# A change to a kernel

A Trainium2 kernel in raw Bass. Each change is traced through the code before it is run; then its result is given, and at the end why.

## The inputs

From the reference program:

~~~python
D_MODEL = 1024
BATCH = 1
SEQ = 256
DEPTH = 2
GRID_W = 64
CTX_LEN = 256
N_MIXERS = 2
N_A_LAYERS = (DEPTH + 1) // 2
N_B_LAYERS = DEPTH // 2
D_FF = 2816
N_MOD = 9
EPS = 1e-6
ROPE_BASE = 10000.0
Q_BLOCK = 128
NEG_INF = -1e30
A_HEADS = 8
A_HEAD_DIM = 64
A_V_DIM = 2 * A_HEAD_DIM
A_QKV_COLS = 3 * A_HEADS * A_V_DIM
A_WIDTH = A_HEADS * A_V_DIM
B_Q_HEADS = 16
B_KV_HEADS = 4
B_HEAD_DIM = 64
B_GROUP = B_Q_HEADS // B_KV_HEADS
B_QKV_COLS = (B_Q_HEADS + 2 * B_KV_HEADS) * B_HEAD_DIM
B_WIDTH = B_Q_HEADS * B_HEAD_DIM
WINDOW = 128
BAND_BLOCK = 128
DEPTH_2 = 1
N_HEADS_DIL = 6
N_HEADS_MOBA = 6
N_HEADS_MEM = 4
N_HEADS_MIX = N_HEADS_DIL + N_HEADS_MOBA + N_HEADS_MEM
HEAD_DIM = D_MODEL // N_HEADS_MIX
W_DIL = N_HEADS_DIL * HEAD_DIM
W_MOBA = N_HEADS_MOBA * HEAD_DIM
W_MEM = N_HEADS_MEM * HEAD_DIM
MIX_WIDTH = W_DIL + W_MOBA + W_MEM
IN_WIDTH = 3 * W_DIL + 3 * W_MOBA + W_MEM
DIL_CONFIGS = ((128, 1), (512, 4), (2048, 16))
MOBA_BLOCK = 256
MOBA_TOPK = 3
def setup_inputs(seed=0):
    out = dict(first_inputs(seed))
    for name, value in second_inputs(seed + 1).items():
        if name != "x":
            out[name + "_2"] = value
    return out
def setup_inputs(seed=0):
    import zlib
    import numpy as np
    out = dict(_drawn_inputs(seed))
    spreads = {}
    factors = {'a_q_gain': 2.822,
     'a_k_gain': 2.705,
     'b_q_gain': 7.103,
     'b_k_gain': 7.031,
     'b_sink': 8.0,
     'qg_dil_2': 5.651,
     'kg_dil_2': 5.344,
     'qg_moba_2': 5.583,
     'kg_moba_2': 5.316,
     'qg_mem_2': 4.609,
     'kg_mem_2': 4.853,
     'g_memtok_2': 3.481,
     'og_dil_2': 15.614,
     'og_moba_2': 15.169,
     'og_mem_2': 20.372,
     'g_ffn_2': 11.875}
    for name, (base, spread) in spreads.items():
        noise = np.random.default_rng([zlib.crc32(name.encode()), seed]).standard_normal(out[name].shape)
        drawn = base * np.exp(spread * noise) if base else spread * noise
        out[name] = jnp.asarray(drawn.astype(out[name].dtype))
    for name, factor in factors.items():
        out[name] = (out[name] * factor).astype(out[name].dtype)
    return out
~~~

## The kernel

This version passes the check below. Parts that the changes do not touch are left out, as marked.

~~~python
from contextlib import ExitStack
import concourse.bass as bass
from concourse import mybir
F32 = mybir.dt.float32
F32R = mybir.dt.float32r
F16 = mybir.dt.float16
U32 = mybir.dt.uint32
ACT = mybir.ActivationFunctionType
ALU = mybir.AluOpType
AX_X = mybir.AxisListType.X
P = 128
D = 1024
# ... lines 13 to 17 left out
R = 4
AHEAD = 3
HEAD = 64
# ... lines 21 to 32 left out
BATCH = {host: START_BATCHES + n for n, (host, _) in enumerate(ADA_HOST)}
BATCH_MAX = 10
SIDE_ADDS = 4 * ADA_TILES
C_AT = 2 * (BATCH_MAX - 1)
EXPERT_CHUNKS = 128
TOPK = 16
HALF_TURN = [(p + 16) % 32 for p in range(32)]
PEER_ROWS = 16
TOKENS_PER_GROUP = 4
ROUTE_CHUNKS = 44
# ... lines 43 to 48 stand in the diff
SMALL = {}
_at = 0
for _name, _n in (("a_q", 1), ("a_k", 1), ("a_sub", 1), ("b_q", 1), ("b_k", 1), ("dil_q", 1), ("dil_k", 1),
                  ("moba_q", 1), ("moba_k", 1), ("mem_q", 1), ("mem_k", 1), ("g_mix", KC), ("g_mem", KC),
                  ("og", KC), ("g_ffn", KC), ("one", 1), ("pick", 2 * KC - 1), ("sink", 16), ("lam", 4 * HEAD), ("c", 2 * KC),
                  ("ada_b", 2 * ADA_CHUNKS)):
    SMALL[_name] = (_at, _n)
    _at += _n
N_SMALL = _at
def stream_plan():
    at, first = 0, {}
    for name, n in (("ada0", ADA_TILES * ADA_PART[0]), ("wi0", 2 * FC), ("wo0", KC * WO_T), ("qkv_a", 24),
# ... lines 61 to 65 left out
        first[name] = at
        at += n
    return first, at
FIRST, N_TILES = stream_plan()
def hosted_groups():
    at, got = len(ADA_ORDER), {}
# ... lines 72 to 78 left out
def ring_plan():
    at, first = 0, {}
    for name, n in (("wi0", 2 * FC), ("wo0", KC * WO_T), ("qkv_a", 24),
# ... lines 82 to 86 left out
        first[name] = at
        at += n
    return first, at
# ... lines 90 to 98 left out
def program(nc, w_stream, x_in, mem_in, small_in, const_in, rope_in, fan_in, mask_in, bias_in, sub_in, gelu_dram, out):
    with ExitStack() as ctx:
        def sb(name, shape, at, dt=F32):
            return nc.alloc_sbuf_tensor_at(name, shape, dt, offset=at)
        def sem(name):
            return ctx.enter_context(nc.semaphore(name))
        KB = 1024
# ... lines 106 to 109 left out
        X = sb("X", [P, HALVES, KC, NT], base + 48 * KB)
# ... lines 111 to 123 left out
        bias = sb("bias", [P, 12, 2, NT], arena + 24 * KB)
# ... lines 125 to 131 left out
        S = sb("S", [P, 2, PEER_ROWS, P], arena + 8 * KB)
# ... lines 133 to 141 left out
        sel = sb("sel", [P, 2, 2, P], arena + 60 * KB)
        gate_tok = sb("gate_tok", [P, 2, P], arena + 62 * KB)
# ... lines 144 to 157 left out
        ident, ones, ones_head, rot = (consts[:, n, :] for n in range(4))
# ... lines 159 to 164 left out
        mem = sb("mem", [P, KC, NT], scratch + 27 * KB + 128)
        dens = sb("dens", [P, KC, 4, 2], scratch + 35 * KB + 128)
        o_sums = sb("o_sums", [P, KC, 4], scratch + 35 * KB + 384)
        o_root = sb("o_root", [P, KC, 4], scratch + 35 * KB + 512)
        row_pick = sb("row_pick", [P, 2 * BATCH_MAX - 1 + STRIP], scratch + 35 * KB + 640)
        G = sb("G", [P, P, NT], gates_at)
        peer_at = gates_at + 128 * KB
        idx_T = sb("idx_T", [P, 4, NT], peer_at)
# ... lines 173 to 178 stand in the diff
        gelu_in = sb("gelu_in", [P, R, NT], base + 60 * KB)
        pw = sb("pw", [P, 2, NT], peer_at + 2 * KB)
        pw_hi = sb("pw_hi", [P, 2, NT], peer_at + 4 * KB, F32R)
        pw_lo = sb("pw_lo", [P, 2, NT], peer_at + 6 * KB, F32R)
        zeros = sb("zeros", [P, 512], peer_at + 12 * KB)
        ident_kept = sb("ident_kept", [P, P], peer_at + 14 * KB)
        sums_tok = sb("sums_tok", [P, 2, D], base)
        bank = [ctx.enter_context(nc.psum_tensor(f"bank{n}", [P, 512], F32)) for n in range(8)]
# ... lines 187 to 197 left out
        tile_used = sem("tile_used")
# ... lines 199 to 235 left out
        def of(stage, name):
            key = f"{stage}_{name}"
            if key not in stage_sems:
                stage_sems[key] = sem(key)
            return stage_sems[key]
# ... lines 241 to 253 left out
        def modulated(layer, shift, scale):
            return (lambda c, half: mod_col(layer, scale, c, half)), (lambda c, half: mod_col(layer, shift, c, half))
# ... lines 256 to 260 left out
        for name, halves, groups, src, (scale, shift), summed in (
# ... lines 262 to 271 left out
            NORMS[name] = dict(halves=halves, groups=groups, src=src, scale=scale, shift=shift, summed=summed,
# ... lines 273 to 288 left out
        def piece_count(u, m, half=None):
            at = sum(len(pieces(n)) for n in range(u))
            return at + 1 + max(k for k, (row, hv) in enumerate(pieces(u)) if row == m and half in (None, hv, *hv))
# ... lines 292 to 370 left out
        STRIPS = {"wi0": bank[4], "pair_a": bank[5], "wi1": bank[4], "wi2": bank[4]}
# ... lines 372 to 384 left out
        def wi_steps(engine, f, step, unrolled=False):
# ... lines 386 to 390 left out
            elif n > 1:
                with engine.Fori(1, n) as i:
# ... lines 393 to 397 left out
            if rest < last:
                with engine.Fori(rest, last) as i:
# ... lines 400 to 420 left out
        def _(sp):
            for to, src in ((small[:, :], small_in), (consts[:, :, :], const_in)):
                sp.dma_start(to, src).then_inc(in_loaded, 16)
# ... lines 424 to 426 left out
            def fetch(to, n):
                return sp.dma_start(to, w_stream[bass.ds(n, 1)].rearrange("o p n -> p (o n)"))
            def load_tile(stage, at, i=0):
                if isinstance(i, int):
# ... lines 431 to 433 left out
                if not isinstance(i, int):
# ... lines 435 to 444 left out
            def load_side(f, j, half):
                groups = HOSTED[f"wi{f}"]
                added = SIDE_ADDS * groups_before(f) + SIDE_ADDS // 2 * half
                if isinstance(j, int) and j == 0 and half == 0:
                    sp.wait_ge(hl_ready, norm_done(("pre0", "post0", "pre1")[f]))
                if not (isinstance(j, int) and added + SIDE_ADDS * j == 0):
# ... lines 451 to 460 left out
            for n, g in enumerate(ADA_ORDER):
# ... lines 462 to 498 left out
        def _(act):
            chain = [0]
            def link(ins):
                chain[0] += 1
                ins.then_inc(act_chain, 1)
                act.wait_ge(act_chain, chain[0])
# ... lines 505 to 528 left out
            def norm_by_halves(name, split_next, between):
# ... lines 530 to 535 left out
                def high(step):
                    half, c = step // KC, step % KC
                    act.wait_ge(z_ready, n["chunk_at"] + step + 1)
                    nc.scalar.activation(H[:, half, 0, c, :], z_buf(c)[:, half_cols("LC"[half])], ACT.Identity,
                                         bias=n["shift"](c, half), scale=n["scale"](c, half)).then_inc(hh_ready, 1)
# ... lines 541 to 555 left out
            def norm(name, before={}):
                n = NORMS[name]
                hv = n["halves"]
                def high(c):
# ... lines 560 to 564 left out
                    else:
                        for b in range(len(hv)):
                            half = "LC".index(hv[b])
                            ins = nc.scalar.activation(H[:, half, 0, c, :], z_buf(c)[:, b * NT:(b + 1) * NT], ACT.Identity,
                                                       bias=n["shift"](c, half), scale=n["scale"](c, half))
# ... lines 570 to 582 left out
                else:
                    at = 0
                    for g, (chunks, size) in enumerate(n["groups"]):
                        for c in chunks:
# ... lines 587 to 589 left out
                            nc.scalar.activation(cols(stage_sq[:, at % 2, :], hv), n["src"](c), ACT.Square,
                                                 scale=size ** -0.5).then_inc(sq_ready, 1)
# ... lines 592 to 603 left out
            def squares(update, m, halves):
# ... lines 605 to 607 left out
                src = X[:, :, m, :] if halves == "LC" else X[:, "LC".index(halves), m, :]
                to = squares_of(m)[:, half_cols(halves)]
                nc.scalar.activation(to.rearrange("p (a n) -> p a n", a=2) if halves == "LC" else to, src, ACT.Square,
                                     scale=D ** -0.5).then_inc(x_sq_ready, 1)
# ... lines 612 to 617 left out
            def ffn(f, halves, update):
                w = width(halves)
                t0, t1 = RING[f"wi{f}"], RING[f"wo{f}"]
                if f == 0:
                    act.wait_ge(mem_loaded, 16)
                    ins = nc.scalar.activation(mem_squares[:, :, :], mem[:, :, :], ACT.Square, scale=D ** -0.5)
                    ins.then_inc(mem_sq, 1)
                link(nc.scalar.activation(tiny[:, 8:9], tiny[:, 0:1], ACT.Silu))
                def chunks(i, side, done):
# ... lines 627 to 638 left out
                    if f == 0 and isinstance(i, int) and i == 0:
                        act.wait_ge(mem_sums, 1)
                        nc.scalar.activation(mem_rs[:, :], bank[6][:, 0:NT], ACT.Sqrt, bias=tiny[:, 0:1]
                                             ).then_inc(mem_root, 1)
                        link(nc.scalar.activation(tiny[:, 8:9], tiny[:, 0:1], ACT.Silu))
# ... lines 644 to 647 left out
            def project(stage, early=None):
# ... lines 649 to 659 left out
                for k, t in enumerate(tiles):
# ... lines 661 to 663 left out
                    if early and k == len(tiles) - 1:
                        early(0)
# ... lines 666 to 674 left out
                    if t["kind"] == "n":
# ... lines 676 to 678 left out
                        nc.scalar.activation(stage_sq[:, y % 2, 0:w], proj_bank(k)[:, 0:w], ACT.Square,
                                             scale=HEAD ** -0.5).then_inc(of(stage, "sq_ready"), 1)
                    if k >= 1 and not (stage == "proj_c" and k == len(tiles) - 1):
                        root(k - 1)
                if stage == "proj_c":
                    early(1)
# ... lines 685 to 687 left out
                if stage == "qkv_b":
                    early(1)
            def attend_a():
                def exps(u):
# ... lines 692 to 696 left out
                    for c in range(2):
                        ins = nc.scalar.activation(probs[:, u % 3, c, 0:hi - lo], bank[2 * (u % 2) + c][:, 0:hi - lo], ACT.Exp,
                                                   bias=tiny[:, 16 + 2 * (u % 2) + c:17 + 2 * (u % 2) + c], scale=1.0,
# ... lines 700 to 710 left out
                def o_out(p):
# ... lines 712 to 714 left out
                    nc.scalar.activation(stage_sq[:, p % 2, :], value_bank("pair_a", p)[:, :], ACT.Square, scale=P ** -0.5
# ... lines 716 to 722 left out
                def high(c):
                    act.wait_ge(of("pair_a", "o_turned"), c + 1)
                    nc.scalar.activation(h_ap(0, c, "LC"), cols(head_bank(c), "LC"), ACT.Identity, bias=tiny[:, 1:2],
                                         scale=sm("a_sub")).then_inc(of("pair_a", "oh_ready"), 1)
# ... lines 727 to 749 left out
            def attention(pair):
                plan = PAIRS[pair]
                units, per = plan["units"], plan["per"]
                def exps(u):
# ... lines 754 to 759 left out
                    for c in range(2):
                        ins = nc.scalar.activation(probs[:, u % 3, c, 0:n], logits(pair, u, c, n), ACT.Exp,
                                                   bias=tiny[:, 16 + 2 * (u % 2) + c:17 + 2 * (u % 2) + c], scale=1.0,
# ... lines 763 to 821 left out
            for c in range(KC):
                nc.scalar.activation(cols(x_squares[:, c, :], "LC"), X[:, :, c, :], ACT.Square, scale=D ** -0.5
# ... lines 824 to 860 left out
            act.dma_start(bias[:, :, :, :], bias_in).then_inc(table_loaded, 16)
# ... lines 862 to 874 left out
            def gelu_table():
                link(nc.scalar.activation(tiny_gelu, zeros[:, 0:1], ACT.Gelu))
            tiny_gelu = gelu_in[:, 0, 0:1]
            gelu_table()
            def early(i, q, first=False, at=0):
                split(t0 + at + q + AHEAD, i, R)
                gelu_out(i, q, first, at)
            def gelu_out(i, q, first=False, at=0):
                act.wait_ge(tile_used, t0 + at + q + 1 + R * i)
                if not first:
# ... lines 885 to 888 left out
                act.dma_start(gelu_dram[bass.ds(c, 1)].rearrange("o p n -> p (o n)"), gelu[:, q, :]
                              ).then_inc(gelu_stored[q], 16)
            for q in range(R):
                early(0, q, True)
            with act.Fori(1, EXP_CHUNKS // R) as i:
                for q in range(R):
                    early(i, q)
            act.wait_ge(of("peer", "top_ready"), 1)
            nc.scalar.activation(best_v[:, :, :, :], best_v[:, :, :, :], ACT.Exp).then_inc(of("peer", "exp_ready"), 1)
            gelu_table()
# ... lines 899 to 907 stand in the diff
                                     bank[b][:, :].rearrange("p (q e) -> p e q", q=TOKENS_PER_GROUP), ACT.Copy,
# ... lines 909 to 917 stand in the diff
                for q in range(R):
                    spread_step(i, q)
            for q in range(R - 1):
                spread_step(SPREAD_GROUPS // R - 1, q)
            split(t0 + EARLY_CHUNKS - 1 + AHEAD)
            def load_gelu(i, q):
                act.dma_start(gelu_in[:, q, :], gelu_dram[bass.ds(R * i + q, 1)].rearrange("o p n -> p (o n)")
                              ).then_inc(gelu_loaded[q], 16)
# ... lines 926 to 928 left out
            for k in (SPREAD_GROUPS - 2, SPREAD_GROUPS - 1):
                gates_out(k, k % R, TOKENS_PER_GROUP * k)
# ... lines 931 to 934 left out
            gelu_out(SPREAD_GROUPS // R - 1, R - 1, at=ROUTE_CHUNKS)
# ... lines 936 to 944 left out
            with act.Fori(0, EARLY_CHUNKS // R - 1) as i:
# ... lines 946 to 967 left out
            with act.Fori(0, (EXPERT_CHUNKS - EARLY_CHUNKS) // 2 - 2) as i:
# ... lines 969 to 975 left out
        def _(dve):
            chain = [0]
            def link(ins):
                chain[0] += 1
                ins.then_inc(dve_chain, 1)
                dve.wait_ge(dve_chain, chain[0])
            def split(t, i=0, per=0):
                if isinstance(i, int):
# ... lines 984 to 990 left out
            def batch_store(host):
# ... lines 992 to 995 left out
                src = STRIPS[host][:, 0:8 * n].rearrange("p (j n v) -> p n j v", j=4, v=2)
                nc.vector.tensor_tensor(to, src, added[:, :, :, None].to_broadcast([P, n, 4, 2]), ALU.add
                                        ).then_inc(mod_stored, 1)
            def start_store(b):
                dve.wait_ge(turned, b + 1)
                to, added = modulation(0, len(ADA_ORDER))
                src = bank[6 + b][:, 0:16].rearrange("p (j n v) -> p n j v", j=4, v=2)
                for n in range(2):
                    g = ADA_ORDER[2 * b + n]
                    ins = nc.vector.tensor_tensor(to[:, g, :, :], src[:, n, :, :],
                                                  added[:, g, :][:, :, None].to_broadcast([P, 4, 2]), ALU.add)
                ins.then_inc(mod_stored, 1)
            def norm(name, after={}):
# ... lines 1009 to 1019 left out
                for g, (chunks, _) in enumerate(n["groups"]):
                    rs = stage_rs[:, g % 2, :]
                    dve.wait_ge(rs_ready, n["group_at"] + g + 1)
                    for c in chunks:
                        if c >= 4:
                            dve.wait_ge(hl_ready, n["chunk_at"] + c - 3)
                        if n["shift"] is None:
                            ins = nc.vector.scalar_tensor_tensor(out=cols(z_buf(c), hv), in0=n["src"](c),
                                                                 scalar=n["scale"](c, 0), in1=cols(rs, hv),
                                                                 op0=ALU.mult, op1=ALU.mult)
                        else:
                            ins = nc.vector.tensor_tensor(cols(z_buf(c), hv), n["src"](c), cols(rs, hv), ALU.mult)
# ... lines 1032 to 1075 left out
            def update(m, half, src, gate):
                return nc.vector.scalar_tensor_tensor(out=X[:, half, m, :], in0=src, scalar=gate, in1=X[:, half, m, :],
# ... lines 1078 to 1105 left out
            def ffn(f, layer, which, halves, up):
                w = width(halves)
                t0, t1 = RING[f"wi{f}"], RING[f"wo{f}"]
                def side_tile(j, n):
                    before = groups_before(f)
                    dve.wait_ge(side_loaded[n % 2], 16 * (2 * before + n // 2 + 1) + 32 * j)
                    for k in range(2):
                        for v in range(2):
                            add = 4 * n + 2 * k + v
                            src, scale = ada_side[:, n % 2, k * 512:(k + 1) * 512], cs[:, 2 * n + k, C_AT + v:C_AT + v + 1]
                            if add >= 2:
                                dve.wait_ge(side_added, SIDE_ADDS * before + add - 1 + SIDE_ADDS * j)
                                ins = nc.vector.scalar_tensor_tensor(out=part[:, v, :], in0=src, scalar=scale,
                                                                     in1=part[:, v, :], op0=ALU.mult, op1=ALU.add)
                            else:
                                if not (isinstance(j, int) and before + j == 0):
                                    dve.wait_ge(part_summed, before + j)
                                ins = nc.vector.tensor_scalar(part[:, v, :], src, scale, None, ALU.mult)
                            ins.then_inc(side_added, 1)
                def chunks(i, side, done):
# ... lines 1126 to 1144 left out
                    if f == 0 and isinstance(i, int) and i == 0:
                        dve.wait_ge(mem_root, 1)
                        link(nc.vector.reciprocal(mem_rs[:, :], mem_rs[:, :]))
# ... lines 1148 to 1168 left out
            def project(stage, early=None):
# ... lines 1170 to 1187 left out
                def second(k):
# ... lines 1189 to 1195 left out
                    src = bank[4 + z % 2][:, 0:w]
                    if t["kind"] == "v":
                        c = t["c"] + (int(t["to"][1]) if stage == "proj_c" else 0)
                        to = (Vc if stage == "proj_c" else V)[:, 0:w // P, c * P:(c + 1) * P]
                        ins = nc.vector.tensor_copy(to, src.rearrange("p (k e) -> p k e", e=P))
                    elif t["kind"] == "s":
                        ins = nc.vector.tensor_copy(S[:, :, t["c"], :], src.rearrange("p (k e) -> p k e", e=P))
# ... lines 1203 to 1258 left out
            def attend_a():
# ... lines 1260 to 1286 left out
                def variance(heads):
                    part = slice(heads[0], heads[-1] + 1)
                    dve.wait_ge(of("pair_a", "o_summed"), heads[-1] + 1)
                    link(nc.vector.tensor_tensor(o_root[:, part, :], dens[:, part, :, 0], dens[:, part, :, 0], ALU.mult))
# ... lines 1291 to 1306 left out
                link(nc.vector.tensor_tensor(tiny[:, 6:7], tiny[:, 5:6], tiny[:, 4:5], ALU.subtract))
                link(nc.vector.tensor_scalar(tiny[:, 6:7], tiny[:, 6:7], -LAM_INIT, None, ALU.add))
# ... lines 1309 to 1341 left out
            def attention(pair):
                plan = PAIRS[pair]
                units, per = plan["units"], plan["per"]
                def maxima(u):
# ... lines 1346 to 1355 left out
                    for c in range(2):
                        src = bank[2 * b + c][:, 0:n]
# ... lines 1358 to 1360 left out
                        else:
                            add = bias[:, head, q, :] if head < 12 else zeros[:, 0:NT]
                            least = -3.0e38
                        ins = nc.vector.tensor_tensor_reduce(logits(pair, u, c, n), src, add, SCALE, least,
                                                             ALU.add, ALU.max, top[:, c:c + 1])
                    link(ins)
# ... lines 1367 to 1370 left out
                def weigh(u):
# ... lines 1372 to 1377 left out
                    if pair == "pair_b":
                        link(nc.vector.tensor_tensor(den, den, tiny[:, 36 + 2 * r:38 + 2 * r], ALU.add))
                    link(nc.vector.reciprocal(den, den))
# ... lines 1381 to 1403 left out
            link(nc.vector.memset(row_pick[:, :], 0.0))
            nc.vector.memset(row_pick[:, 2 * BATCH_MAX - 1:2 * BATCH_MAX], 1.0)
            link(nc.vector.memset(tiny[:, :], 0.0))
            nc.vector.memset(tiny[:, 0:1], EPS).then_inc(const_made, 1)
            dve.wait_ge(in_loaded, 32)
            nc.vector.tensor_copy(ident_kept[:, :], ident).then_inc(of("peer", "ident_kept"), 1)
# ... lines 1410 to 1415 left out
            link(nc.vector.tensor_scalar(sm("a_sub"), sm("a_sub"), 1.0 - LAM_INIT, None, ALU.mult))
            nc.vector.tensor_reduce(strip_sum[:, :], ident.rearrange("p (n w) -> p w n", w=STRIP)[:, 0:C_AT + 2, :], AX_X,
# ... lines 1418 to 1426 left out
            def first_norm():
# ... lines 1428 to 1433 left out
                def shifted(c):
                    for half in range(HALVES):
                        ins = nc.vector.tensor_scalar(stage_y[:, c % 2, half * NT:(half + 1) * NT],
                                                      z_buf(c)[:, half * NT:(half + 1) * NT], n["scale"](c, half),
# ... lines 1438 to 1479 left out
            link(nc.vector.tensor_reduce(turn_sign, rot, AX_X, ALU.add, negate=True))
# ... lines 1481 to 1514 left out
            def best16(rows):
                def each(op):
                    for row in rows:
                        ins = op(*row)
                    link(ins)
# ... lines 1520 to 1524 left out
            own_lows = [n for n in range(ROUTE_CHUNKS) if not any(n in steps for steps in POOL_LOWS)]
# ... lines 1526 to 1532 left out
            link(nc.vector.tensor_copy(top_f[:, :, :, :], top_i[:, :, :, :]))
# ... lines 1534 to 1542 left out
            link(ins)
# ... lines 1544 to 1548 left out
            link(ins)
            link(nc.vector.tensor_copy(half_f[:, :, :, :], half_i[:, :, :, :]))
            for t in range(2):
                ins = nc.vector.tensor_tensor(gate_tok[:, t, :].rearrange("p (h k) -> p h k", k=TOPK),
                                              best_v[:, t, :, :], best_v[:, t, :, 0:1].to_broadcast([P, 8, TOPK]),
                                              ALU.subtract)
            link(ins)
            nc.vector.tensor_copy(best_v[:, :, :, :].rearrange("p t h k -> p t (h k)"), gate_tok[:, :, :]
                                  ).then_inc(of("peer", "top_ready"), 1)
            count = iota[:, 0:TOPK]
            dve.wait_ge(of("peer", "iota_ready"), 1)
            for t in range(2):
                for a in range(2):
                    for n in own_lows[4 + 4 * (2 * t + a):][:2]:
                        route_low(n)
                    link(nc.vector.tensor_tensor(
                        match[:, :, :, :],
                        half_f[:, t, a, :].rearrange("p (h k) -> p h k", k=TOPK)[:, :, :, None].to_broadcast(
                            [P, 8, TOPK, TOPK]),
                        count[:, None, None, :].to_broadcast([P, 8, TOPK, TOPK]), ALU.is_equal))
                    keys = top_f[:, t, :, :].rearrange("p (h a) j -> p h a j", a=2)[:, :, a, :]
                    link(nc.vector.tensor_tensor(match[:, :, :, :], match[:, :, :, :],
                                                 keys[:, :, None, :].to_broadcast([P, 8, TOPK, TOPK]), ALU.mult))
                    for n in own_lows[4 + 4 * (2 * t + a) + 2:][:2]:
# ... lines 1573 to 1579 stand in the diff
            for t in range(2):
                ins = nc.vector.tensor_reduce(gate_sum[:, 0, t, :], best_v[:, t, :, :], AX_X, ALU.add)
            link(ins)
            link(nc.vector.reciprocal(gate_sum[:, 1, :, :], gate_sum[:, 0, :, :]))
            for t in range(2):
                ins = nc.vector.tensor_tensor(gate_tok[:, t, :].rearrange("p (h k) -> p h k", k=TOPK),
# ... lines 1586 to 1592 stand in the diff
                                                op0=ALU.mult, op1=ALU.subtract))
            link(nc.vector.tensor_copy(idx_T[:, 2, :], gate16[:, :]))
            dve.wait_ge(lo_ready, split_at(RING["peer"] + ROUTE_CHUNKS + AHEAD))
            def onehots(i, q, first):
                k = R * i + q
# ... lines 1598 to 1606 stand in the diff
                        out=spread1[:, q % 2, n, :, :], in0=iota16[:, None, :].to_broadcast(both),
                        scalar=idx_T[:, 0, bass.ds(tok + n, 1)], in1=idx_T[:, 2:4, bass.ds(tok + n, 1)].to_broadcast(both),
                        op0=ALU.is_equal, op1=ALU.mult)
                ins.then_inc(of("peer", "gated"), 1)
                split(RING["peer"] + ROUTE_CHUNKS + q + AHEAD, i, R)
            for q in range(R):
                onehots(0, q, True)
            with dve.Fori(1, SPREAD_GROUPS // R) as i:
                for q in range(R):
# ... lines 1616 to 1618 left out
            def weight(c, b, src):
                nc.vector.tensor_tensor(pw[:, b, :], src, G[:, c, :], ALU.mult).then_inc(of("peer", "w_ready"), 1)
# ... lines 1621 to 1627 left out
            dve.wait_ge(of("peer", "gates"), NT // TOKENS_PER_GROUP)
# ... lines 1629 to 1638 left out
            with dve.Fori(0, EARLY_CHUNKS // R - 1) as i:
# ... lines 1640 to 1654 left out
            with dve.Fori(0, (EXPERT_CHUNKS - EARLY_CHUNKS) // 2 - 2) as i:
# ... lines 1656 to 1666 left out
        def _(pool):
            def norm_by_halves(name):
                n = NORMS[name]
                for step in range(2 * KC):
# ... lines 1671 to 1675 left out
                    nc.gpsimd.tensor_scalar(stage_y[:, c % 2, cut], z_buf(c)[:, cut], n["scale"](c, half),
                                            n["shift"](c, half), ALU.mult, ALU.add).then_inc(y_ready, 1)
            def norm(name):
                n = NORMS[name]
                for c in range(KC):
# ... lines 1681 to 1683 left out
                    for b in range(len(n["halves"])):
                        half = "LC".index(n["halves"][b])
                        cut = slice(b * NT, (b + 1) * NT)
                        ins = nc.gpsimd.tensor_scalar(stage_y[:, c % 2, cut], z_buf(c)[:, cut], n["scale"](c, half),
# ... lines 1688 to 1719 left out
            nc.gpsimd.iota(iota[:, :], [[1, P]], base=0, channel_multiplier=0, allow_small_or_imprecise_dtypes=True
# ... lines 1721 to 1724 left out
        def _(pe):
            def passes(to, s, block_at, hi, lo, first, last):
                cut = slice(block_at * P, (block_at + 1) * P)
                nc.tensor.matmul(to, w_hi[:, s, cut], hi, start=first, stop=False, skip_group_check=True)
# ... lines 1729 to 1736 left out
            def strips(to, n, tile, row, first):
                for k in range(2):
                    at = STRIP * ((2 * n + k) % 4)
                    ins = nc.tensor.matmul(to[at:at + STRIP, :], cs[:, 2 * n + k, C_AT - 2 * row:C_AT - 2 * row + STRIP],
                                           tile[:, k * 512:(k + 1) * 512], start=first and n < 2, stop=n >= 2, skip_group_check=True)
# ... lines 1742 to 1757 left out
            def side_sum(f, j):
                to, first = STRIPS[f"wi{f}"], 2 * BATCH_MAX - 1
                pe.wait_ge(side_added, SIDE_ADDS * (groups_before(f) + j + 1))
                for v in range(2):
                    for half in range(2):
                        at, cut = STRIP * (2 * v + half), slice(half * NT, (half + 1) * NT)
                        ins = nc.tensor.matmul(to[at:at + STRIP, cut], row_pick[:, first - 2 * j - v:first - 2 * j - v + STRIP],
# ... lines 1765 to 1776 left out
            def sums(name):
# ... lines 1778 to 1780 left out
                for g, (chunks, _) in enumerate(n["groups"]):
# ... lines 1782 to 1798 left out
            def first_by_halves(name, targets, t0):
                n = NORMS[name]
                for step in range(2 * KC):
                    half, k = step // KC, step % KC
                    pe.wait_ge(hl_ready, n["chunk_at"] + step + 1)
                    for at, to in enumerate(targets):
# ... lines 1805 to 1812 left out
            def first_products(name, targets, t0, halves):
# ... lines 1814 to 1817 left out
                if name in ("post1", "ffn_c"):
                    keep_warm(bank[3], 3)
                w = width(halves)
                for k in range(KC):
                    pe.wait_ge(hl_ready, NORMS[name]["chunk_at"] + k + 1)
                    for n, to in enumerate(targets):
# ... lines 1824 to 1837 left out
            def ffn(f, name, halves, update):
                w = width(halves)
                t0, t1 = RING[f"wi{f}"], RING[f"wo{f}"]
                def steps(i, side, done):
                    if isinstance(i, int) and i == 0:
# ... lines 1843 to 1854 left out
                    for q in range(4):
                        product(bank[q], t0 + q, halves, i, 4)
                        if q == 1 and hosts(f) and isinstance(i, int) and i <= hosts(f):
# ... lines 1858 to 1895 left out
            def project(stage, name=None, early=None):
# ... lines 1897 to 1917 left out
                def rotation(k):
# ... lines 1919 to 1926 left out
                    if t["kind"] == "v":
                        for b in range(w // P):
                            ins = nc.tensor.transpose(to[:, b * P:(b + 1) * P], stage_raw[:, k % 2, b * P:(b + 1) * P],
                                                      ident)
# ... lines 1931 to 1940 left out
                for k in range(end + 2 if not early else end - 4):
# ... lines 1942 to 1945 left out
                if stage == "qkv_b":
# ... lines 1947 to 1950 left out
                    early(0)
                    tile_product(end - 1)
                    head_sums(end - 2)
                    early(1)
                    head_sums(end - 1)
                if stage == "proj_c":
# ... lines 1957 to 1961 left out
                    early(0)
                    early(1)
# ... lines 1964 to 1966 left out
                    early(2)
                    early(None)
                    head_sums(end - 1)
            def attend_a():
# ... lines 1971 to 1983 left out
                def transposes(u):
# ... lines 1985 to 1989 left out
                    for b in range((hi - lo) // P):
                        ins = nc.tensor.transpose(turn_bank(u)[:, b * P:(b + 1) * P], probs[:, u % 3, 0, b * P:(b + 1) * P],
                                                  ident)
                    ins.then_inc(of("pair_a", "tr_ready"), 1)
                def values(p):
# ... lines 1995 to 1998 left out
                    for q in range(4):
                        cut = slice(q * P, (q + 1) * P)
                        first = unit_keys("pair_a", q)[0] // P
                        for k in range(first, 4):
                            ins = nc.tensor.matmul(value_bank("pair_a", p)[:, cut], t[:, k, cut], V[:, k, p * P:(p + 1) * P],
                                                   start=k == first, stop=k == 3)
                    ins.then_inc(of("pair_a", "pv_ready"), 1)
                last = len(units_a)
                for u in range(last + LAG + 1):
# ... lines 2008 to 2012 left out
                    if last <= u < last + LAG:
                        keep_warm(bank[5], 1 + u - last)
# ... lines 2015 to 2021 left out
            def turn_heads(heads):
                for c in heads:
# ... lines 2024 to 2026 left out
                    for q in range(4):
                        cut = slice(q * P, (q + 1) * P)
                        ins = nc.tensor.transpose(head_bank(c)[:, cut], Q[:, c, cut], ident)
                    ins.then_inc(of("pair_a", "o_turned"), 1)
            def first_heads(targets, t0):
                turn_heads(range(4))
                for k in range(KC):
                    pe.wait_ge(of("pair_a", "ol_ready"), k + 1)
                    for n, to in enumerate(targets):
# ... lines 2036 to 2042 left out
            def attention(pair):
# ... lines 2044 to 2068 left out
                def transposes(u):
# ... lines 2070 to 2076 left out
                    for c in range(2):
                        for b in range((hi - lo) // P):
                            ins = nc.tensor.transpose(bank[4 + c][:, b * P:(b + 1) * P],
                                                      probs[:, u % 3, c, b * P:(b + 1) * P], ident)
# ... lines 2081 to 2100 left out
                def first(u):
# ... lines 2102 to 2113 left out
                return first, steps
            def keep_warm(to, n):
                for _ in range(n):
                    nc.tensor.matmul(to[:, :], ident_kept[:, :], zeros[:, :], start=True, stop=True)
# ... lines 2118 to 2156 left out
            first, steps = attention("pair_b")
            project("qkv_b", "mix_b", first)
# ... lines 2159 to 2163 left out
            first, steps = attention("pair_c")
            project("proj_c", None, first)
# ... lines 2166 to 2170 left out
            t1, t2 = t0 + EARLY_CHUNKS, t0 + 2 * EARLY_CHUNKS
            pe.wait_ge(of("peer_q", "z_ready"), PEER_ROWS)
            def early_up(i, q, first=False, at=0):
                if not (first and q < 2):
                    pe.wait_ge(of("peer", "gelu"), at + R * i + q - 1)
                product(bank[4 + q % 2], t0 + at + q, "L", i, R)
            for q in range(R):
                early_up(0, q, True)
# ... lines 2179 to 2215 stand in the diff
                product(bank[4 + b], t, "L", i, per)
            def down(t, c, b, i=0, per=0, first=False):
                pe.wait_ge(lo_ready, split_at(t) + 1 + per * i)
                pe.wait_ge(of("peer", "w_lo"), c + 1)
                for half in range(2):
                    toks = slice(half * P, (half + 1) * P)
                    for n, (weights, tile) in enumerate(((pw_hi, w_hi), (pw_hi, w_lo), (pw_lo, w_hi))):
                        for dh in range(2):
                            ins = nc.tensor.matmul(bank[2 * half + dh][:, :], weights[:, b, toks],
                                                   tile[:, t % R, dh * 512:(dh + 1) * 512],
                                                   start=first and n == 0, stop=True, skip_group_check=True)
                ins.then_inc(tile_used, 1)
            for q in range(R):
                down(t1 + q, q, q % 2, first=q == 0)
            with pe.Fori(1, EARLY_CHUNKS // R) as i:
# ... lines 2231 to 2234 left out
            with pe.Fori(0, (EXPERT_CHUNKS - EARLY_CHUNKS) // 2 - 1) as i:
# ... lines 2236 to 2242 left out
            for c in range(KC):
                dh, cut = c // 4, slice(c * P, (c + 1) * P)
                for half, got in enumerate(("act_tok", "dve_tok")):
# ... lines 2246 to 2249 left out
def kernel(**inputs):
# ... lines 2251 to 2269 left out
    first = EARLY_CHUNKS
    experts = [*up[:first], *down[:first], up[first], up[first + 1]]
    for c in range(first + 2, EXPERT_CHUNKS):
# ... lines 2273 to 2323 left out
    bias = np.zeros((12, NT, NT))
    for h in range(6):
        bias[h] = np.where(count > 0, (np.log(np.maximum(count, 1)) - slopes[2 * h] * dist) / SCALE, NEG)
        bias[6 + h] = np.where(dist >= 0, -slopes[2 * h + 1] * dist / SCALE, NEG)
    bias = bias.astype(f32).reshape(12, 2, P, NT).transpose(2, 0, 1, 3)
    subs = np.stack([a["peer_subkeys_1_2"][0], a["peer_subkeys_2_2"][0]], 1).reshape(PEER_ROWS, P, P).transpose(2, 0, 1)
    arrays = dict(
        w_stream=w_stream, x_in=np.stack([tokens(a["x"][0]), tokens(a["ctx"][0])], 1),
        mem_in=tokens(a["mem_2"][0]), small_in=small, const_in=consts, rope_in=rope, fan_in=np.kron(np.eye(KC), np.ones((1, P))).reshape(KC, KC, P), mask_in=mask, bias_in=bias,
# ... lines 2333 to 2344 left out
~~~

## The check

Each version is built for the chip and then run in the instruction-level simulator with its race detector on. The run must end, and the outputs must be finite and agree with the reference within bounds. A version can fail by a data race, a semaphore race, a deadlock, NaN or inf, wrong values, a read of memory that it has not written, or a refusal by the build. The simulator fills memory that was never written with NaN and refuses most reads of bytes that still belong to an earlier tile.

## Change 1, to the kernel above

~~~diff
--- before.py
+++ after.py
@@ -43,6 +43,7 @@
 EXP_CHUNKS = 32
 SPREAD_GROUPS = 256 // TOKENS_PER_GROUP
 EARLY_CHUNKS = ROUTE_CHUNKS + SPREAD_GROUPS
+LEADS = (5, 10, SPREAD_GROUPS // R - 1)
 GATE_SCALE = 2.0 ** 15
 POOL_LOWS = (range(0, 13), range(17, 27))
 UPDATES = (("LC", 1), ("LC", 2), ("LC", 1), ("LC", 1), ("L", 0), ("L", 0), ("L", 0))
@@ -173,6 +174,7 @@
         iota = sb("iota", [P, P], peer_at + 11 * KB)
         spread1 = sb("spread1", [P, 2, TOKENS_PER_GROUP, 2, P], peer_at + 4 * KB, F16)
         spread2 = sb("spread2", [P, 2, TOKENS_PER_GROUP, P], peer_at + 8 * KB, F16)
+        column_off = sb("column_off", [P, 2, P], peer_at + 11 * KB + 512, F16)
         iota16 = sb("iota16", [P, P], peer_at + 10 * KB, F16)
         gate16 = sb("gate16", [P, NT], peer_at + 10 * KB + 256, F16)
         gelu = sb("gelu", [P, R, NT], base + 56 * KB)
@@ -899,9 +901,25 @@
             with act.Fori(0, (ROUTE_CHUNKS - EXP_CHUNKS) // R) as i:
                 for q in range(R):
                     early(i, q, at=EXP_CHUNKS)
+            early(0, 0, True, ROUTE_CHUNKS)
             for n in range(3):
                 act.wait_ge(of("peer", "idx_tr"), n + 1)
                 nc.scalar.activation(idx_T[:, n, :], bank[n][:, 0:NT], ACT.Copy).then_inc(of("peer", "idx_ready"), 1)
+            def columns(i, q):
+                k = R * i + q
+                tok = TOKENS_PER_GROUP * k
+                if not (isinstance(k, int) and k < 2):
+                    act.wait_ge(of("peer", "spread"), k - 1)
+                for n in range(2):
+                    ins = nc.scalar.activation(column_off[:, n, :], iota16[:, :], ACT.Abs, scale=-1.0,
+                                               bias=idx_T[:, 1, bass.ds(tok + 2 + n, 1)])
+                ins.then_inc(of("peer", "column_off"), 1)
+                act.wait_ge(of("peer", "column_off"), k + 1)
+                nc.scalar.activation(spread2[:, q % 2, 2:4, :], column_off[:, :, :], ACT.Relu, scale=-1.0, bias=1.0
+                                     ).then_inc(of("peer", "columns"), 1)
+            act.wait_ge(of("peer", "idx_ready"), 2)
+            act.wait_ge(of("peer", "iota16_ready"), 1)
+            columns(0, 0)
             def gates_out(k, b, tok):
                 act.wait_ge(of("peer", "spread"), k + 1)
                 nc.scalar.activation(G[:, :, bass.ds(tok, TOKENS_PER_GROUP)],
@@ -909,9 +927,10 @@
                                      scale=1.0 / GATE_SCALE).then_inc(of("peer", "gates"), 1)
             def spread_step(i, q, first=False):
                 k = R * i + q
-                early(i, q, at=ROUTE_CHUNKS)
                 if not (first and q == 0):
+                    early(i, q, at=ROUTE_CHUNKS)
                     gates_out(k - 1, (q - 1) % R, TOKENS_PER_GROUP * (k - 1))
+                columns(i + (q + 1) // R, (q + 1) % R)
             for q in range(R):
                 spread_step(0, q, True)
             with act.Fori(1, SPREAD_GROUPS // R - 1) as i:
@@ -1573,7 +1592,10 @@
                         route_low(n)
                     ins = nc.vector.tensor_reduce(sel[:, a, t, :].rearrange("p (h k) -> p h k", k=TOPK),
                                                   match[:, :, :, :], AX_X, ALU.add)
-                    link(ins)
+                    if t == a == 1:
+                        ins.then_inc(of("peer", "chosen"), 1)
+                    else:
+                        link(ins)
             for n in own_lows[20:]:
                 route_low(n)
             dve.wait_ge(of("peer", "exp_ready"), 1)
@@ -1586,7 +1608,14 @@
                                               best_v[:, t, :, :],
                                               gate_sum[:, 1, t, :][:, :, None].to_broadcast([P, 8, TOPK]), ALU.mult)
             ins.then_inc(of("peer", "routed"), 1)
-            nc.vector.tensor_copy(iota16[:, :], iota[:, :])
+            nc.vector.tensor_copy(iota16[:, :], iota[:, :]).then_inc(of("peer", "iota16_ready"), 1)
+            dve.wait_ge(of("peer", "iota16_ready"), 1)
+            def columns(q, tok):
+                for n in range(2):
+                    nc.vector.tensor_scalar(spread2[:, q % 2, n, :], iota16[:, :], idx_T[:, 1, bass.ds(tok + n, 1)], None,
+                                            ALU.is_equal)
+            dve.wait_ge(of("peer", "idx_ready"), 2)
+            columns(0, 0)
             dve.wait_ge(of("peer", "idx_ready"), 3)
             link(nc.vector.tensor_scalar(gate16[:, :], idx_T[:, 2, :], GATE_SCALE, None, ALU.mult))
             link(nc.vector.scalar_tensor_tensor(out=idx_T[:, 3, :], in0=idx_T[:, 2, :], scalar=GATE_SCALE, in1=gate16[:, :],
@@ -1598,9 +1627,8 @@
                 if not (first and q < 2):
                     dve.wait_ge(of("peer", "spread"), k - 1)
                 tok = TOKENS_PER_GROUP * k
-                for n in range(TOKENS_PER_GROUP):
-                    nc.vector.tensor_scalar(spread2[:, q % 2, n, :], iota16[:, :], idx_T[:, 1, bass.ds(tok + n, 1)], None,
-                                            ALU.is_equal)
+                if not (first and q == 0):
+                    columns(q, tok)
                 both = [P, 2, P]
                 for n in range(TOKENS_PER_GROUP):
                     ins = nc.vector.scalar_tensor_tensor(
@@ -2179,37 +2207,51 @@
             with pe.Fori(1, ROUTE_CHUNKS // R) as i:
                 for q in range(R):
                     early_up(i, q)
-            keep_warm(bank[3], 6)
-            pe.wait_ge(of("peer", "routed"), 1)
-            for n in range(3):
-                for t in range(2):
-                    src = sel[:, n, t, :] if n < 2 else gate_tok[:, t, :]
-                    ins = nc.tensor.transpose(bank[n][:, t * P:(t + 1) * P], src, ident)
-                ins.then_inc(of("peer", "idx_tr"), 1)
-            def spread(i, q, first):
+            def spread(i, q, first=False):
                 k = R * i + q
                 pe.wait_ge(of("peer", "gated"), k + 1)
-                if first:
-                    pe.wait_ge(of("peer", "idx_ready"), 3)
-                else:
+                pe.wait_ge(of("peer", "columns"), k + 1)
+                if not first:
                     pe.wait_ge(of("peer", "gates"), k - 3)
                 for n in range(TOKENS_PER_GROUP):
                     for part in range(2):
                         ins = nc.tensor.matmul(bank[q][:, n * P:(n + 1) * P], spread2[:, q % 2, n, :],
                                                spread1[:, q % 2, n, part, :], start=part == 0, stop=part == 1)
                 ins.then_inc(of("peer", "spread"), 1)
+            def up_ahead(i, q, lead):
+                early_up(i + (q + lead) // R, (q + lead) % R, at=ROUTE_CHUNKS)
+            early_up(0, 0, at=ROUTE_CHUNKS)
+            early_up(0, 1, at=ROUTE_CHUNKS)
+            pe.wait_ge(of("peer", "chosen"), 1)
+            for n in range(3):
+                if n == 2:
+                    pe.wait_ge(of("peer", "routed"), 1)
+                for t in range(2):
+                    src = sel[:, n, t, :] if n < 2 else gate_tok[:, t, :]
+                    ins = nc.tensor.transpose(bank[n][:, t * P:(t + 1) * P], src, ident)
+                ins.then_inc(of("peer", "idx_tr"), 1)
+            early_up(0, 2, at=ROUTE_CHUNKS)
+            pe.wait_ge(of("peer", "idx_ready"), 3)
             for q in range(R):
-                early_up(0, q, at=ROUTE_CHUNKS)
                 spread(0, q, True)
-            with pe.Fori(1, SPREAD_GROUPS // R - 1) as i:
+                up_ahead(0, q, 3)
+            with pe.Fori(1, LEADS[0]) as i:
                 for q in range(R):
-                    early_up(i, q, at=ROUTE_CHUNKS)
-                    spread(i, q, False)
-            for q in range(R - 1):
-                early_up(SPREAD_GROUPS // R - 1, q, at=ROUTE_CHUNKS)
-                spread(SPREAD_GROUPS // R - 1, q, False)
-            spread(SPREAD_GROUPS // R - 1, R - 1, False)
-            early_up(SPREAD_GROUPS // R - 1, R - 1, at=ROUTE_CHUNKS)
+                    spread(i, q)
+                    up_ahead(i, q, 3)
+            for n, lead in enumerate((2, 1)):
+                for q in range(R):
+                    spread(LEADS[n], q)
+                    if q:
+                        up_ahead(LEADS[n], q, lead)
+                with pe.Fori(LEADS[n] + 1, LEADS[n + 1]) as i:
+                    for q in range(R):
+                        spread(i, q)
+                        up_ahead(i, q, lead)
+            for q in range(R):
+                spread(LEADS[2], q)
+                if q:
+                    up_ahead(LEADS[2], q, 0)
             pe.wait_ge(of("peer", "ident_kept"), 1)
             pe.wait_ge(of("peer", "gates"), SPREAD_GROUPS)
             def up(t, b, i=0, per=0):
~~~

### Trace

1. The diff, in order.
 - `LEADS = (5, 10, SPREAD_GROUPS // R - 1)`, which is (5, 10, 15).
 - New `column_off`, [P,2,P] F16, at `peer_at + 11 KB + 512`.
 - ACT: `early(0, 0, True, ROUTE_CHUNKS)` is placed before the index copies. `columns` writes `column_off` and `spread2[:, q % 2, 2:4, :]`. `spread_step` skips `early` for its first trip and adds `columns` for the next group.
 - DVE: the last `sel` reduction increments `chosen` instead of linking. `iota16_ready` is new, and `columns` writes only slots 0:2.
 - PE: `keep_warm(bank[3], 6)` goes, the transposes are split by `chosen` and `routed`, `spread` waits for `columns`, and the up products run 3, 2, 1 then 0 groups ahead.

2. Space at `peer_at`. `idx_T` takes 0 to 4 KB, `spread1` 4 to 8 KB and `spread2` 8 to 10 KB. `iota16` takes 256 bytes at 10 KB, `gate16` 512 bytes after it, and `iota` 512 bytes at 11 KB. `column_off` is 2*128*2 = 512 bytes, so it ends at 12 KB, where `zeros` begins. No printed tensor placed from `peer_at` overlaps it.

3. Are the new ACT values right? Abs gives |idx - e|, at most 127 and exact in F16. Relu with scale -1 and bias 1.0 gives 1 where the distance is 0, otherwise 0. That equals the DVE `is_equal` result. The Trainium skill says relu and abs stand in every table set, and ACTIVATE takes an immediate or a per-partition bias. Operands are in SBUF. Whether the builder accepts 1.0 as a float bias is not printed.

4. Who writes the inputs of `columns`? `iota16` comes from DVE, guarded by `act.wait_ge(of("peer", "iota16_ready"), 1)`. `idx_T[:, 1, :]` is ACT's own copy, guarded by `idx_ready` 2. The Abs to Relu dependency is closed by `act.wait_ge(of("peer", "column_off"), k + 1)`. The next Abs overwrites `column_off` after the preceding Relu on the same queue, and the Trainium skill describes ScalarE as strict FIFO. That is a write after a read, with no value carried.

5. `spread2` reuse. Group k uses slot k % 2. ACT waits `spread >= k - 1`, so groups 0 to k-2 have been read. For k=2 the wait is for 1, for k=63 it is for 62. DVE has the same wait. PE reads after `gated >= k+1` and `columns >= k+1`. Groups 0 and 1 touch fresh slots. This pairing closes.

6. The transposes. `sel` for a=0 and a=1 is complete at `chosen`, because earlier reductions are linked and the last carries the increment. `gate_tok` is read only for n=2, after `routed`. Spread 0 overwrites bank 0 after `idx_ready` 3, so the ACT copies of banks 0 to 2 are over. The removed `link` leaves `chain[0]` and `dve_chain` in step, since both skip the same increment.

7. Do the up products cover each group once? Ahead of the spreads: 0, 1, 2. With lead 3, k=0..19 gives 3..22. At i=5, q=1..3 with lead 2 gives 23..25; i=6..9 gives 26..41. At i=10, q=1..3 with lead 1 gives 42..44; i=11..14 gives 45..60. At i=15, q=1..3 gives 61..63. All 64, in order.

8. Deadlock at the start? `own_lows` is 13..16 and 27..43, 21 entries. Entries up to index 19 (n=42) are issued before `chosen`. If `route_low(n)` prepares tile n+AHEAD, tile 45 is ready for `early_up(0, 1, at=44)`; the body is left out. `early_up` 44 needs gelu 43 and `early_up` 45 needs gelu 44, both from the earlier ACT loop. `early_up` 46 needs gelu 45, which the moved `early` supplies before the index copies. No cycle here.

9. Deadlock in the steady state? At k=10, PE runs spread 10 and then up 57, which needs gelu count 56, so chunk 55. ACT produces chunk 55 in step k=11, after step 10's `gates_out(9)` and `columns(11)`, which need spreads 9 and 9 only. Tile 57's high part is split in ACT step 10, its low part in DVE `onehots(10)`. No cycle. Near the end, up 107 needs gelu count 106, from step 61, which needs spread 60 through step 61's `gates_out`; that is available.

10. The moved `early` itself. The signature is `def early(i, q, first=False, at=0)`, so `early(0, 0, True, ROUTE_CHUNKS)` passes `first=True`. `gelu_out` then runs with `first=True`, and the body under `if not first:` is skipped. In the kernel before the change this chunk was issued as `early(i, q, at=ROUTE_CHUNKS)`, with `first` false. Which protection is lost?

11. `gelu_out` writes `gelu[:, q, :]` and issues `act.dma_start(gelu_dram[...], gelu[:, q, :]).then_inc(gelu_stored[q], 16)`. With R=4, chunk 44 uses slot 0, as did chunk 40. Chunk 40 is `early(2, 0, at=32)`, the last trip of the 32..43 loop, i=0..2. The DMA of chunk 40 reads `gelu[:, 0, :]`. The next writer of slot 0 is chunk 44's Gelu. A slot wait on `gelu_stored[0]` fits exactly the guard `if not first:`, whose first use is `early(0, q, True)` for chunks 0..3, when no store is outstanding. The guarded line is left out, but no other printed line in this stretch waits on `gelu_stored`.

12. Could another wait cover it? Between the store of 40 and the Gelu of 44, ACT runs chunks 41, 42 and 43. Their guards concern slots 1, 2 and 3, so chunks 37 to 39. `tile_used >= t0 + 45` orders PE's product only; PE waits on `gelu`, which marks the activation and not the store. The Trainium skill says DMA completion is known only by the full semaphore count, and that issue order on one engine does not give completion. So the read of slot 0 by the DMA of chunk 40 and the write by ACT are unordered. This step corrects any comfort from step 8: the placement is live, but the flag is wrong.

13. Later waits on `gelu_stored[0]` come at chunk 48, after the overwrite. They cannot repair the order. At run time the store is probably finished, so values would likely match, but the race detector looks at ordering.

14. Weighing. Banks, coverage, `spread2` slots and liveness hold on the printed lines. The fault met first is the Gelu output of chunk 44 into `gelu[:, 0, :]` against chunk 40's store, missing the guard because `first` is True. The remaining doubt is that the guarded line is unseen. The forecast is a reported data race.

Verdict before the run: it fails with a data race (chance of passing: 13 in 100).

### Result

The version failed with a data race.

~~~text
RaceCondition: Single-core race (core 0)
WRITE(gelu_115) without proper synchronization with prior op READ(gelu_115) that updates gelu_stored0 to 176, but this WRITE only waited on gelu_stored0 >= 160. The prior op is SDMA packets on HWDGE queue of Activation (qActDynamicHW) engines 0,1,2,3,4,5,6,7,8,9,10,11,12,13,14,15 (#45 on engine 0).
Prior Instruction I-3862 : ACT DMACopy out=[dt.float32@gelu_scratch_set:R[Activation_tmp_3860][[256, 128], [1, 256]], R64[Activation_bcreg1_lo:Activation_bcreg1_hi]] in=[dt.float32@gelu_115_set:[[1024, 128], [1, 256]], R64[Activation_bcreg1_lo:Activation_bcreg1_hi]] queue=qActDynamicHW mode=Copy oob_is_err=True cce_op=AluOpType.bypass single_packet=False ant_dge_precooked=True  update:S[gelu_stored0]+=16
Current Instruction I-3919 : ACT Activation wait:S[tile_used]>=425 out=[dt.float32@gelu_115_set:[[1024, 128], [1, 256]]] in=[dt.float32@bank4_set:[[512, 128], [1, 256]], 0, 1, 0] func=ActivationFunctionType.Gelu  update:S[peer_gelu]++1
~~~

## Trying a fix

Steps 10 to 12 found this fault. The message's 176 is 11 stores of 16 on slot 0, chunks 0 to 40; the 160 reached stops at chunk 36. The repair must drop `True`, restoring the skipped guard.

~~~diff
--- before.py
+++ after.py
@@ -902,5 +902,5 @@
                 for q in range(R):
                     early(i, q, at=EXP_CHUNKS)
-            early(0, 0, True, ROUTE_CHUNKS)
+            early(0, 0, at=ROUTE_CHUNKS)
             for n in range(3):
                 act.wait_ge(of("peer", "idx_tr"), n + 1)
~~~

The call now has the arguments that `spread_step(0, 0, True)` passed before the change, so the guard, likely a wait for `gelu_stored[0]` at 176, precedes chunk 44's Gelu. That store depends on nothing later, so no cycle arises. Chunks 45 to 47 already come through `spread_step` without the flag. The remaining risk is a second fault in `columns`, in the reuse of `column_off`, or in the shifted up products, which this race may have hidden. Chance of passing: 84 in 100.

The patched version failed with a data race.

~~~text
RaceCondition: Single-core race (core 0)
WRITE(column_off_112) without proper synchronization with prior op READ(column_off_112) which is Activation instruction #1421, but this WRITE is only synchronized with Activation instructions through #1420.
Prior Instruction I-3934 : ACT Activation wait:S[peer_column_off]>=1 out=[dt.float16@spread2_111_set+256:[[1024, 128], [1, 256]]] in=[dt.float16@column_off_112_set:[[256, 128], [1, 256]], 1, -1, 0] func=ActivationFunctionType.Relu  update:S[peer_columns]++1
Current Instruction I-3935 : ACT Activation out=[dt.float16@column_off_112_set:[[256, 128], [1, 128]]] in=[dt.float16@iota16_113_set:[[128, 128], [1, 128]], dt.float32@idx_T_108_set+262:[[1024, 128], [1, 1]], -1, 0] func=ActivationFunctionType.Abs 
~~~

### A second try, on top of the first

The run shows the first fault is gone and a second one that it hid now shows. The READ of `column_off` is Activation #1421, group 0's Relu, whose `update` is `peer_columns`; the WRITE is group 1's first Abs, covered only through #1420, the second Abs counted by `peer_column_off` 1. `columns` waits for its own Abs pair but never for its Relu. Group 1 is exempt from the `spread` wait; for k >= 2, `spread` at k - 1 proves `columns` only up to group k - 2. Step 4 relied on queue order instead. The repair needs `columns` >= k before group k's Abs pair; one wait there covers static and loop calls.

~~~diff
--- before.py
+++ after.py
@@ -911,4 +911,6 @@
                 if not (isinstance(k, int) and k < 2):
                     act.wait_ge(of("peer", "spread"), k - 1)
+                if not (isinstance(k, int) and k == 0):
+                    act.wait_ge(of("peer", "columns"), k)
                 for n in range(2):
                     ins = nc.scalar.activation(column_off[:, n, :], iota16[:, :], ACT.Abs, scale=-1.0,
~~~

Group k's Abs pair now starts after k increments of `columns`, one per earlier Relu, so group k - 1 has finished reading `column_off`. The awaited Relu is earlier on the same queue and waits for nothing later, so no cycle arises. A register k already appears in the `spread` wait. `spread2` keeps its wait on PE. What remains is a fault further into the spreads or the new lead schedule, which neither run has reached. Chance of passing: 80 in 100.

The patched version passed the check.

The run confirms both cures under the check; the patched version was not run on a chip. The first edit restores a guard whose body is left out, so the try rested on likely lines, and the second run bore it out. The first edit was run alone and left the second race; the second was run only with the first in place. With both in place, chunk 44's Gelu waits for a store, and each Abs pair after group 0's waits for the preceding Relu.

## Why change 1 failed

Two rules decide the case.

For the first race, the full semaphore count tells that a DMA is done; its having been issued earlier on the same engine gives a later compute instruction no such order. Before the change, `spread_step` issued this chunk with `first` false, and the guard in `gelu_out` protected it. A chip could store chunk 44's values in chunk 40's place. This was not run on a chip.

For the second race, the check wants a later ACT instruction that overwrites what an earlier one reads to be ordered after that earlier instruction's completion, by a wait on it or on something ordered after it, or by an explicit drain. It does not take ACT's queue order for such an order. Before the change there was no `column_off`, so nothing here had to be protected. The wait on `column_off` orders Relu after its own Abs pair and says nothing about the next pair. Whether a chip would ever show this second race was not run.

The trace in hindsight. The forecast was right about the first fault. Steps 10 to 12 decided it; steps 10 and 11 inferred the left-out guard, and the runs bear it out.

Step 4 is false in holding that FIFO order alone makes the next Abs safe. The second run reported that very reuse of `column_off`, and the patched version passes with a wait there. Step 14 does not weigh `column_off`.

Step 9 is false in "which needs spread 60 through step 61's `gates_out`": `early` comes before `gates_out` in that step, so ACT's own `spread` waits ahead of gelu count 106 reach only spread count 60, groups 0 to 59, through step 60. No cycle follows either way.

Step 8 rested on a guess about `route_low`; the patched version keeps that order and ends. Step 3's doubt about the bias 1.0 is settled, since the build was accepted.

To carry over. When one trip of a software-pipelined loop is moved out by hand, check each positional flag such as `first`: a compute instruction that overwrites a buffer slot used before must still be ordered after the DMA that reads it is done, as by a wait on that DMA's full count. Each new write by an engine's instruction to a single scratch buffer reused each trip must be ordered by a wait after its last reader too, even when reader and writer share an engine such as ACT, where an explicit drain serves as well.
